# Weight-ring slot order, prefetch order and split points around the forgetting-attention value projection

A Trainium2 kernel in raw Bass, reviewed for correctness before it was run.

## The reference

~~~python
import jax, jax.numpy as jnp
from jax import lax
import numpy as np
D_MODEL = 1024
BATCH = 1
SEQ = 1024
DEPTH = 1
CHUNK = 64
PLE_DIM = 256
HEAD_DIM = 64
SWA_HEADS = 8
SWA_KV_HEADS = 2
SWA_GROUP = SWA_HEADS // SWA_KV_HEADS
WINDOW = 128
SWA_BLOCK = WINDOW
FOX_HEADS = 8
FOX_BLOCK = 128
D_FF = 4 * D_MODEL
N_BRANCH = 2
RMS_EPS = 1e-6
SWA_Q = SWA_HEADS * HEAD_DIM
SWA_KV = SWA_KV_HEADS * HEAD_DIM
FOX_W = FOX_HEADS * HEAD_DIM
GATE_W = N_BRANCH * D_MODEL
SPLIT_POINTS = tuple(np.cumsum([SWA_Q, SWA_KV, SWA_KV, FOX_W, FOX_W, FOX_W, FOX_HEADS]).tolist())
D_IN = SPLIT_POINTS[-1] + GATE_W
def alibi_slopes(n_heads):
    return jnp.asarray(np.array([2.0 ** (-8.0 * (h + 1) / n_heads) for h in range(n_heads)], dtype=np.float32))
def rms_norm(x, g):
    x32 = x.astype(jnp.float32)
    y = x32 * lax.rsqrt(jnp.mean(jnp.square(x32), axis=-1, keepdims=True) + RMS_EPS)
    return (y * g.astype(jnp.float32)).astype(x.dtype)
def sliding_window_attention(q, k, v, sinks):
    B, S = q.shape[0], q.shape[1]
    nb = S // SWA_BLOCK
    SB = SWA_BLOCK
    qb = q.reshape(B, nb, SB, SWA_KV_HEADS, SWA_GROUP, HEAD_DIM)
    kb = k.reshape(B, nb, SB, SWA_KV_HEADS, HEAD_DIM)
    vb = v.reshape(B, nb, SB, SWA_KV_HEADS, HEAD_DIM)
    def band(t):
        prev = jnp.pad(t[:, :-1], ((0, 0), (1, 0), (0, 0), (0, 0), (0, 0)))
        return jnp.concatenate([prev, t], axis=2)
    k_band, v_band = band(kb), band(vb)
    s = jnp.einsum('bnqkgd,bnskd->bnkgqs', qb, k_band).astype(jnp.float32) * (HEAD_DIM ** -0.5)
    qi = jnp.arange(SB)[:, None] + SB
    si = jnp.arange(2 * SB)[None, :]
    chunk_diff = qi // CHUNK - si // CHUNK
    band_ok = (chunk_diff >= 0) & (chunk_diff <= WINDOW // CHUNK)
    real_key = (jnp.arange(nb)[:, None, None] > 0) | (si >= SB)[None]
    mask = band_ok[None] & real_key
    slopes = alibi_slopes(SWA_HEADS).reshape(SWA_KV_HEADS, SWA_GROUP)
    alibi = -slopes[:, :, None, None] * jnp.abs(qi - si).astype(jnp.float32)
    s = jnp.where(mask[None, :, None, None], s + alibi[None, None], -jnp.inf)
    sink = jnp.broadcast_to(sinks.astype(jnp.float32).reshape(SWA_KV_HEADS, SWA_GROUP)[None, None, :, :, None, None],
                            s.shape[:-1] + (1,))
    probs = jax.nn.softmax(jnp.concatenate([s, sink], axis=-1), axis=-1)[..., :-1]
    out = jnp.einsum('bnkgqs,bnskd->bnqkgd', probs.astype(v.dtype), v_band)
    return out.reshape(B, S, SWA_Q)
def forgetting_attention(q, k, v, f_logit):
    B, S = q.shape[0], q.shape[1]
    nb = S // FOX_BLOCK
    log_f = jax.nn.log_sigmoid(f_logit.astype(jnp.float32))
    c = jnp.cumsum(log_f, axis=1)
    c_k = c.transpose(0, 2, 1)
    kh = k.transpose(0, 2, 1, 3)
    vh = v.transpose(0, 2, 1, 3)
    q_blocks = q.reshape(B, nb, FOX_BLOCK, FOX_HEADS, HEAD_DIM).transpose(1, 0, 3, 2, 4)
    c_blocks = c.reshape(B, nb, FOX_BLOCK, FOX_HEADS).transpose(1, 0, 3, 2)
    k_pos = jnp.arange(S)
    scale = HEAD_DIM ** -0.5
    def one_block(args):
        qb, cq, n = args
        s = jnp.einsum('bhqd,bhsd->bhqs', qb, kh).astype(jnp.float32) * scale
        s = s + cq[..., None] - c_k[:, :, None, :]
        q_pos = n * FOX_BLOCK + jnp.arange(FOX_BLOCK)
        s = jnp.where((k_pos[None, :] <= q_pos[:, None])[None, None], s, -jnp.inf)
        probs = jax.nn.softmax(s, axis=-1)
        return jnp.einsum('bhqs,bhsd->bhqd', probs.astype(vh.dtype), vh)
    out = lax.map(one_block, (q_blocks, c_blocks, jnp.arange(nb, dtype=jnp.int32)))
    return out.transpose(1, 0, 3, 2, 4).reshape(B, S, FOX_W)
def first_inputs(seed: int = 0) -> dict:
    key = jax.random.key(seed)
    ks = jax.random.split(key, 18)
    def dense(k, fan_in, fan_out):
        return jax.random.normal(k, (DEPTH, fan_in, fan_out), jnp.float32) * fan_in ** -0.5
    def gain(k, shape):
        return 1.0 + 0.02 * jax.random.normal(k, shape, jnp.float32)
    return {
        "x": jax.random.normal(ks[0], (BATCH, SEQ, D_MODEL), jnp.float32),
        "p": jax.random.normal(ks[1], (DEPTH, BATCH, SEQ, PLE_DIM), jnp.float32),
        "g_mix": gain(ks[2], (DEPTH, D_MODEL)),
        "w_in": dense(ks[3], D_MODEL, D_IN),
        "b_forget": 3.0 + 0.5 * jax.random.normal(ks[4], (DEPTH, FOX_HEADS), jnp.float32),
        "swa_sinks": 0.5 * jax.random.normal(ks[5], (DEPTH, SWA_HEADS), jnp.float32),
        "w_br_swa": dense(ks[6], SWA_Q, D_MODEL),
        "w_br_fox": dense(ks[7], FOX_W, D_MODEL),
        "w_mix_out": dense(ks[8], D_MODEL, D_MODEL),
        "g_mlp": gain(ks[9], (DEPTH, D_MODEL)),
        "w_ff1": dense(ks[10], D_MODEL, D_FF),
        "w_ff2": dense(ks[11], D_FF, D_MODEL),
        "g_ple": gain(ks[12], (DEPTH, D_MODEL)),
        "w_ple_gate": dense(ks[13], D_MODEL, D_MODEL),
        "w_ple_proj": dense(ks[14], PLE_DIM, D_MODEL),
        "g_final": gain(ks[15], (D_MODEL,)),
    }
def first_block(x, p, g_mix, w_in, b_forget, swa_sinks, w_br_swa, w_br_fox, w_mix_out,
              g_mlp, w_ff1, w_ff2, g_ple, w_ple_gate, w_ple_proj, g_final):
    B, S = x.shape[0], x.shape[1]
    h = x
    for i in range(DEPTH):
        u = rms_norm(h, g_mix[i])
        z = u @ w_in[i]
        q_a, k_a, v_a, q_b, k_b, v_b, f_b, gate_logits = jnp.split(z, SPLIT_POINTS, axis=-1)
        y_a = sliding_window_attention(
            q_a.reshape(B, S, SWA_HEADS, HEAD_DIM),
            k_a.reshape(B, S, SWA_KV_HEADS, HEAD_DIM),
            v_a.reshape(B, S, SWA_KV_HEADS, HEAD_DIM),
            swa_sinks[i]) @ w_br_swa[i]
        y_b = forgetting_attention(
            q_b.reshape(B, S, FOX_HEADS, HEAD_DIM),
            k_b.reshape(B, S, FOX_HEADS, HEAD_DIM),
            v_b.reshape(B, S, FOX_HEADS, HEAD_DIM),
            f_b + b_forget[i]) @ w_br_fox[i]
        gates = jax.nn.sigmoid(gate_logits).reshape(B, S, N_BRANCH, D_MODEL)
        mixed = gates[:, :, 0] * y_a + gates[:, :, 1] * y_b
        h = h + mixed @ w_mix_out[i]
        u = rms_norm(h, g_mlp[i])
        h = h + jnp.square(jax.nn.relu(u @ w_ff1[i])) @ w_ff2[i]
        ple_gate = jax.nn.sigmoid(rms_norm(h, g_ple[i]) @ w_ple_gate[i])
        h = h + ple_gate * (p[i] @ w_ple_proj[i])
    return rms_norm(h, g_final)
N_MIXERS = 2
N_POOL_LAYERS = (DEPTH + N_MIXERS - 1) // N_MIXERS
N_GLA_LAYERS = DEPTH // N_MIXERS
POOL_WIDTH = D_MODEL
POOL_WINDOWS = (2, 4, 8, 16)
POOL_GROUPS = len(POOL_WINDOWS)
POOL_GROUP_DIM = POOL_WIDTH // POOL_GROUPS
GLA_HEADS = 4
GLA_KEY_WIDTH = D_MODEL // 2
GLA_VALUE_WIDTH = D_MODEL
GLA_HEAD_K = GLA_KEY_WIDTH // GLA_HEADS
GLA_HEAD_V = GLA_VALUE_WIDTH // GLA_HEADS
GLA_GATE_RANK = 16
GLA_GATE_NORMALIZER = 16.0
GLA_IN_WIDTH = 2 * GLA_KEY_WIDTH + 2 * GLA_VALUE_WIDTH + GLA_GATE_RANK
def rms_norm_2(x, w):
    xf = x.astype(jnp.float32)
    y = xf * lax.rsqrt(jnp.mean(xf * xf, axis=-1, keepdims=True) + RMS_EPS)
    return (y * w.astype(jnp.float32)).astype(x.dtype)
def trailing_mean(u, window):
    seq = u.shape[1]
    cs = jnp.cumsum(u.astype(jnp.float32), axis=1)
    lagged = jnp.pad(cs, ((0, 0), (window, 0), (0, 0)))[:, :seq]
    count = jnp.minimum(jnp.arange(1, seq + 1), window).astype(jnp.float32)
    return ((cs - lagged) / count[None, :, None]).astype(u.dtype)
def pool_mixer(h, in_w, group_w, group_b, scale, out_w):
    b, s, _ = h.shape
    u, gate = jnp.split(h @ in_w, 2, axis=-1)
    ug = u.reshape(b, s, POOL_GROUPS, POOL_GROUP_DIM)
    pooled = jnp.stack([trailing_mean(ug[:, :, g], w) for g, w in enumerate(POOL_WINDOWS)],
                       axis=2) - ug
    mixed = jnp.einsum('bsgc,gcd->bsgd', pooled, group_w) + group_b
    y = mixed.reshape(b, s, POOL_WIDTH) * scale * jax.nn.silu(gate)
    return y @ out_w
def gla_mixer(h, in_w, gk_w, gk_b, head_norm_w, out_w):
    b, s, _ = h.shape
    n_chunks = s // CHUNK
    f32 = jnp.float32
    proj = h @ in_w
    q, k, v, gate, gk_low = jnp.split(
        proj, [GLA_KEY_WIDTH, 2 * GLA_KEY_WIDTH, 2 * GLA_KEY_WIDTH + GLA_VALUE_WIDTH,
               2 * GLA_KEY_WIDTH + 2 * GLA_VALUE_WIDTH], axis=-1)
    log_g = jax.nn.log_sigmoid((gk_low @ gk_w + gk_b).astype(f32)) / GLA_GATE_NORMALIZER
    def to_chunks(t, d):
        return t.astype(f32).reshape(b, n_chunks, CHUNK, GLA_HEADS, d)
    qc = to_chunks(q, GLA_HEAD_K) * (GLA_HEAD_K ** -0.5)
    kc = to_chunks(k, GLA_HEAD_K)
    vc = to_chunks(v, GLA_HEAD_V)
    cum = jnp.cumsum(to_chunks(log_g, GLA_HEAD_K), axis=2)
    cum_last = cum[:, :, -1:]
    e_pos, e_neg = jnp.exp(cum), jnp.exp(-cum)
    fwd = jnp.einsum('bnthk,bnshk->bnhts', qc * e_pos, kc * e_neg)
    bwd = jnp.einsum('bnthk,bnshk->bnhts', qc * e_neg, kc * e_pos)
    idx = jnp.arange(CHUNK)
    lower = idx[:, None] >= idx[None, :]
    scores = jnp.where(lower, fwd, bwd)
    o_intra = jnp.einsum('bnhts,bnshv->bnthv', scores, vc)
    q_dec = qc * e_pos
    k_dec = kc * jnp.exp(cum_last - cum)
    chunk_decay = jnp.exp(cum_last[:, :, 0])
    def step(state, inp):
        q_n, k_n, v_n, d_n = inp
        o_n = jnp.einsum('bthk,bhkv->bthv', q_n, state)
        state = state * d_n[..., None] + jnp.einsum('bthk,bthv->bhkv', k_n, v_n)
        return state, o_n
    xs = (jnp.moveaxis(q_dec, 1, 0), jnp.moveaxis(k_dec, 1, 0),
          jnp.moveaxis(vc, 1, 0), jnp.moveaxis(chunk_decay, 1, 0))
    state0 = jnp.zeros((b, GLA_HEADS, GLA_HEAD_K, GLA_HEAD_V), f32)
    _, o_inter = lax.scan(step, state0, xs)
    o = (o_intra + jnp.moveaxis(o_inter, 0, 1)).reshape(b, s, GLA_HEADS, GLA_HEAD_V)
    o = o * lax.rsqrt(jnp.mean(o * o, axis=-1, keepdims=True) + RMS_EPS) * head_norm_w.astype(f32)
    y = o.reshape(b, s, GLA_VALUE_WIDTH).astype(h.dtype) * jax.nn.silu(gate)
    return y @ out_w
def second_inputs(seed: int = 0) -> dict:
    key = jax.random.key(seed)
    ks = jax.random.split(key, 16)
    nrm = jax.random.normal
    f32 = jnp.float32
    NP, NG = N_POOL_LAYERS, N_GLA_LAYERS
    return {
        "x": nrm(ks[0], (BATCH, SEQ, D_MODEL), f32),
        "norm_w": 1.0 + 0.02 * nrm(ks[1], (DEPTH, D_MODEL), f32),
        "pool_in_w": nrm(ks[2], (NP, D_MODEL, 2 * POOL_WIDTH), f32) * D_MODEL ** -0.5,
        "pool_group_w": nrm(ks[3], (NP, POOL_GROUPS, POOL_GROUP_DIM, POOL_GROUP_DIM), f32) * POOL_GROUP_DIM ** -0.5,
        "pool_group_b": 0.02 * nrm(ks[4], (NP, POOL_GROUPS, POOL_GROUP_DIM), f32),
        "pool_scale": 1.0 + 0.1 * nrm(ks[5], (NP, POOL_WIDTH), f32),
        "pool_out_w": nrm(ks[6], (NP, POOL_WIDTH, D_MODEL), f32) * POOL_WIDTH ** -0.5,
        "gla_in_w": nrm(ks[7], (NG, D_MODEL, GLA_IN_WIDTH), f32) * D_MODEL ** -0.5,
        "gla_gk_w": nrm(ks[8], (NG, GLA_GATE_RANK, GLA_KEY_WIDTH), f32) * GLA_GATE_RANK ** -0.5,
        "gla_gk_b": 0.02 * nrm(ks[9], (NG, GLA_KEY_WIDTH), f32),
        "gla_head_norm_w": 1.0 + 0.02 * nrm(ks[10], (NG, GLA_HEAD_V), f32),
        "gla_out_w": nrm(ks[11], (NG, GLA_VALUE_WIDTH, D_MODEL), f32) * GLA_VALUE_WIDTH ** -0.5,
        "final_norm_w": 1.0 + 0.02 * nrm(ks[12], (D_MODEL,), f32),
    }
def second_block(x, norm_w, pool_in_w, pool_group_w, pool_group_b, pool_scale, pool_out_w,
              gla_in_w, gla_gk_w, gla_gk_b, gla_head_norm_w, gla_out_w, final_norm_w):
    h = x
    for i in range(DEPTH):
        normed = rms_norm_2(h, norm_w[i])
        j = i // N_MIXERS
        if i % N_MIXERS == 0:
            h = h + pool_mixer(normed, pool_in_w[j], pool_group_w[j], pool_group_b[j],
                               pool_scale[j], pool_out_w[j])
        else:
            h = h + gla_mixer(normed, gla_in_w[j], gla_gk_w[j], gla_gk_b[j],
                              gla_head_norm_w[j], gla_out_w[j])
    return rms_norm_2(h, final_norm_w)
def setup_inputs(seed=0):
    out = dict(first_inputs(seed))
    for name, value in second_inputs(seed + 1).items():
        if name != "x":
            out[name + "_2"] = value
    return out
def reference(
    x, p, g_mix, w_in, b_forget, swa_sinks, w_br_swa, w_br_fox, w_mix_out, g_mlp, w_ff1, w_ff2,
    g_ple, w_ple_gate, w_ple_proj, g_final, norm_w_2, pool_in_w_2, pool_group_w_2,
    pool_group_b_2, pool_scale_2, pool_out_w_2, gla_in_w_2, gla_gk_w_2, gla_gk_b_2,
    gla_head_norm_w_2, gla_out_w_2, final_norm_w_2,
):
    x = first_block(
        x, p, g_mix, w_in, b_forget, swa_sinks, w_br_swa, w_br_fox, w_mix_out, g_mlp, w_ff1,
        w_ff2, g_ple, w_ple_gate, w_ple_proj, g_final,
    )
    return second_block(
        x, norm_w_2, pool_in_w_2, pool_group_w_2, pool_group_b_2, pool_scale_2, pool_out_w_2,
        gla_in_w_2, gla_gk_w_2, gla_gk_b_2, gla_head_norm_w_2, gla_out_w_2, final_norm_w_2,
    )
_drawn_inputs = setup_inputs
def setup_inputs(seed=0):
    import zlib
    import numpy as np
    out = dict(_drawn_inputs(seed))
    spreads = {}
    factors = {'g_mix': 7.282,
     'swa_sinks': 8.0,
     'g_mlp': 3.03,
     'g_ple': 8.0,
     'norm_w_2': 4.33,
     'pool_group_b_2': 5.348,
     'final_norm_w_2': 2.831}
    for name, (base, spread) in spreads.items():
        noise = np.random.default_rng([zlib.crc32(name.encode()), seed]).standard_normal(out[name].shape)
        drawn = base * np.exp(spread * noise) if base else spread * noise
        out[name] = __import__('jax').numpy.asarray(drawn.astype(out[name].dtype))
    for name, factor in factors.items():
        out[name] = (out[name] * factor).astype(out[name].dtype)
    return out
~~~

## The kernel before

This version passed the check below.

Parts that the change does not touch are left out, as marked.

~~~python
from contextlib import ExitStack
import numpy as np
import concourse.bass as bass
from concourse import mybir
F32 = mybir.dt.float32
F32R = mybir.dt.float32r
ALU = mybir.AluOpType
ACT = mybir.ActivationFunctionType
P = 128
D = 1024
NT = 8
EPS = 1e-6
FAR = 1e38
K = 1024
NRING = 6
class Signal:
    def __init__(self, sem, keys, step=1, past=0):
        self.sem, self.keys, self.step, self.n = sem, list(keys), step, 0
        self.place = {k: past + step * (i + 1) for i, k in enumerate(self.keys)}
        self.end = past + step * len(self.keys)
    def of(self, *key):
        return self.sem, self.place[key]
# ... lines 23 to 35 left out
def build(nc, A, out):
    ctx = ExitStack()
    with ctx:
        def new_sem(name):
            return ctx.enter_context(nc.semaphore(name))
# ... lines 41 to 46 left out
        SIZE = 212832
        ctx.enter_context(nc.sbuf_tensor("arena", [P, SIZE // 4], F32))
# ... lines 49 to 54 left out
        CST = at("CST", o, [P, 4, 128])
        o += 2048
        INV = at("INV", o, [P, 4, 16])
        o += 256
        SM = at("SM", o, [P, 256])
        o += 1024
        OGB = o
        GB = at("GB", o, [P, D])
        o += 4096
        OH = o
        H = at("H", OH, [P, NT, D])
        OU = OH + 32 * K
        UH = at("UH", OU, [P, NT, D], F32R)
        UL = at("UL", OU + 32 * K, [P, NT, D], F32R)
        OX = OU + 64 * K
        RHL = [at(f"RHL{i}", (0, OX)[i], [P, 2, NRING, 1024], F32R) for i in range(2)]
        RH, RL = ([v[:, :, :, :][:, n, :, :] for v in RHL] for n in range(2))
        RAW = [at(f"RAW{i}", (0, OX)[i] + 24 * K, [P, NRING, 1024]) for i in range(2)]
        ident, causal, tri, ones = (CST[:, i, :] for i in range(4))
        PS = ctx.enter_context(nc.psum_tensor("PS", [P, 8, 512], F32))
        def bank(b, n=512):
            return PS[:, b, 0:n]
        small_at = [0]
        def small(n):
            a = small_at[0]
            small_at[0] += n
            assert small_at[0] <= 256
            return SM[:, a:a + n]
        x_v = A["x"].rearrange("b (t p) d -> p (b t) d", p=P)
        p_v = A["p"].rearrange("l b (t p) d -> p (l b t) d", p=P)
        out_v = out.rearrange("b (t p) d -> p (b t) d", p=P)
        def mat(name):
            v = A[name]
            while len(v.shape) > 2:
                v = v.rearrange("a b c -> (a b) c") if len(v.shape) == 3 else v.rearrange("a b c d -> (a b) c d")
            return v
        w_in, w_sa, w_fx, w_mix = mat("w_in"), mat("w_br_swa"), mat("w_br_fox"), mat("w_mix_out")
        w_f1, w_f2, w_pg, w_pp = mat("w_ff1"), mat("w_ff2"), mat("w_ple_gate"), mat("w_ple_proj")
        w_pi, w_gr, w_po = mat("pool_in_w_2"), mat("pool_group_w_2"), mat("pool_out_w_2")
        def row(name):
            v = A[name]
            if len(v.shape) == 2:
                v = v.rearrange("a b -> (a b)")
            return v.partition_broadcast(P)
        def scratch(name, shape):
            return nc.dram_tensor(f"{name}_scratch", shape, F32, kind="Internal").ap()
        gates_d, h2_d = scratch("gates", [2, 7, 4, P, 512]), scratch("h2", [P, NT, D])
        ug_d = {n: scratch(f"ug{n}", [2, P, 2048]) for n in ("B11", "B12", "B21", "B22", "T1", "T2", "T3", "T4")}
        qa_d, qb_d, kb_d = (scratch(n, [4, 2, P, D]) for n in ("qa", "qb", "kb"))
        cn_d = scratch("cn", [64, P])
        loads = []
        def load(parts, n):
            loads.append((parts, n))
            return len(loads) - 1
        def ring(i):
            if i >= N1:
                return 1, (i - N1) % NRING
            first = S_vb.idx[0]
            return 0, (i + 1) % NRING if i < first else ((4, 5, 2, 3)[i - first] if i < first + 4 else (i - first + 2) % NRING)
        def before_in_slot(i):
            return max((j for j in range(i) if ring(j) == ring(i)), default=None)
        class Slab:
            def __init__(self, idx, per, width):
                self.idx, self.per, self.width = idx, per, width
            def load_of(self, k):
                return self.idx[k // self.per]
            def at(self, k, c0, c1):
                (r, s), a = ring(self.load_of(k)), (k % self.per) * self.width
                return RH[r][:, s, a + c0:a + c1], RL[r][:, s, a + c0:a + c1]
        def slab512(w, r0, c0, nk=8):
            idx = []
            for j in range(nk // 2):
                src = w[r0 + 256 * j:r0 + 256 * j + 256, c0:c0 + 512].rearrange("(k p) c -> p k c", p=P)
                idx.append(load([(lambda s: s.rearrange("p (k c) -> p k c", k=2), src)], 1024))
            return Slab(idx, 2, 512)
        def slab256(w, r0, c0, nk=8):
            idx, step = [], min(nk, 4)
            for j in range(nk // step):
                r = r0 + P * step * j
                src = w[r:r + step * P, c0:c0 + 256].rearrange("(k p) c -> p k c", p=P)
                idx.append(load([(lambda s: s[:, 0:step * 256].rearrange("p (k c) -> p k c", k=step), src)], step * 256))
            return Slab(idx, step, 256)
        def slab_misc():
            idx = []
            for k0 in (0, 3, 6):
                nk = min(3, 8 - k0)
                rows = slice(k0 * P, (k0 + nk) * P)
                idx.append(load([
                    (lambda s, nk=nk: s[:, 0:nk * 264].rearrange("p (k c) -> p k c", k=nk)[:, :, 0:256],
                     w_in[rows, 512:768].rearrange("(k p) c -> p k c", p=P)),
                    (lambda s, nk=nk: s[:, 0:nk * 264].rearrange("p (k c) -> p k c", k=nk)[:, :, 256:264],
                     w_in[rows, 2304:2312].rearrange("(k p) c -> p k c", p=P))], nk * 264))
            return Slab(idx, 3, 264)
        S_qa = slab512(w_in, 0, 0)
        S_ms = slab_misc()
        S_qb = slab512(w_in, 0, 768)
        S_kb = slab512(w_in, 0, 1280)
        S_vb = slab512(w_in, 0, 1792)
        S_y = [(slab512(w_fx, 0, 512 * j, 4), slab512(w_sa, 0, 512 * j, 4)) for j in range(2)]
        S_mx = [slab512(w_mix, 0, 512 * j) for j in range(2)]
        N1 = len(loads)
        S_pl = [(slab512(w_pg, 0, 512 * c), slab512(w_pp, 0, 512 * c, 2)) for c in range(2)]
        S_pi = [(slab256(w_pi, 0, 256 * g), slab256(w_pi, 0, D + 256 * g), slab256(w_gr, 256 * g, 0, 2)) for g in range(4)]
        S_po = [slab512(w_po, 0, 512 * j) for j in range(2)]
        NL = len(loads)
        raw_in = [landing(f"raw_in{s}", [(i, n) for i in range(NL) if ring(i)[1] == s for n in range(len(loads[i][0]))])
                  for s in range(NRING)]
        w_high, w_low = signal("w_high", [(i,) for i in range(NL)]), signal("w_low", [(i,) for i in range(NL)])
        w_used = new_sem("w_used")
# ... lines 164 to 187 left out
        XT = [at(f"XT{i}", OX + 4096 * i, [P, D]) for i in ts]
        XM = [at(f"XM{i}", 16 * K + 4096 * i, [P, D]) for i in range(2)]
        XS = [at(f"XS{i}", OX + 48 * K + 4096 * i, [P, D]) for i in range(2)]
# ... lines 191 to 197 left out
        STG = [at(f"STG{i}", OX + 40 * K + 4096 * i, [P, 2, 512], F32R) for i in range(4)]
        kd_keys = [(h, g, r) for h in range(2) for g in range(2) for r in range(2)]
        kd_sum, kd_high, kd_low = signal("kd_sum", [(0,), (1,)]), signal("kd_high", kd_keys), signal("kd_low", kd_keys)
        KD = at("KD", OX, [P, 2, 2, D], F32R)
        VA = at("VA", OX + 16 * K, [P, NT, 2, P], F32R)
        VL = [at(f"VL{i}", OX + 27 * K + 1024 * i, [P, 136]) for i in range(2)]
        VS = [at(f"VS{i}", OX + 29 * K + 1024 * i, [P, 136]) for i in range(2)]
# ... lines 205 to 207 left out
        F, C = small(64), small(64)
        F3, C3 = F.rearrange("p (t h) -> p t h", t=NT), C.rearrange("p (t h) -> p t h", t=NT)
        FT = at("FT", OX + 24 * K, [P, 6, 64])
        CT = at("CT", OX + 26 * K, [P, P])
# ... lines 212 to 215 left out
        QS = at("QS", OH, [P, 4, D], F32R)
        BIAS = at("BIAS", OX + 48 * K, [P, 8, 256])
        T = [at(f"T{i}", OH + (16 + 4 * i) * K, [P, D]) for i in range(2)]
        PRH, PRL = (at(f"PR{n}", OH + (24 + 4 * i) * K, [P, 2, 512], F32R) for i, n in enumerate("HL"))
        OA = [at("OA0", OX + 24 * K, [P, 2, D]), at("OA1", OX + 40 * K, [P, 2, D])]
        TMP = [at(f"TMP{i}", OGB + 2048 * i, [P, 512]) for i in range(2)]
        GST = [at(f"GST{i}", OX + 32 * K + 2048 * i, [P, 512]) for i in range(4)]
# ... lines 223 to 241 left out
        SWA = window_events()
# ... lines 243 to 293 left out
        TU = at("TU", OH, [P, 4, 4, 512])
        TUL = at("TUL", OH, [P, 4, 4, 512], F32R)
        TH = block("TH", OX + 32 * K, F32R)
# ... lines 297 to 312 left out
        VB = at("VB", OH, [P, 8, NT, P], F32R)
        QK = [(at(f"Q{n}", oq, [P, D], F32R), at(f"K{n}", ok, [P, 2, D], F32R)) for n, oq, ok in (
            ("E", OX + 32 * K, OU + 56 * K), ("O", OU, OU + 4 * K), ("F", OX + 4 * K, OX + 8 * K))]
        NC = [at(f"NC{n}", on, [P, D]) for n, on in (("E", OU + 36 * K), ("O", OX + 48 * K), ("F", OX + 52 * K))]
        BAND, EYE = at("BAND", OX + 36 * K, [P, 3 * P], F32R), at("EYE", OX + 38 * K, [P, P], F32R)
        OT = OU + 16 * K
        PFH, PFL = (at(f"PF{n}", OU + 40 * K + 8 * K * i, [P, 4, 512], F32R) for i, n in enumerate("HL"))
        OB = at("OB", OX, [P, 4, D])
        FTILE = {(3, 0): 0, (3, 1): 4, (2, 0): 16, (2, 1): 8, (1, 0): 12, (1, 1): 14, (0, 0): 11, (0, 1): 19}
        TF = {k: at(f"TF{k[0]}{k[1]}", OT + v * K, [P, 256 * (k[0] + 1)]) for k, v in FTILE.items()}
# ... lines 323 to 325 left out
        OAH, OBH = (at(n, OH + 16 * K * i, [P, 4, D], F32R) for i, n in enumerate(("OAH", "OBH")))
        OBL = at("OBL", OX, [P, 4, D], F32R)
        OAL = [at("OAL0", OX + 24 * K, [P, 2, D], F32R), at("OAL1", OX + 40 * K, [P, 2, D], F32R)]
# ... lines 329 to 375 left out
        FOX = head_events()
        fox_steps = steps_of(FOX, [9 / 8 * (k + 1) for k in range(8)] + [83.5] + [83.5 + 1.25 * (k + 1) for k in range(8)] + [1e9])
        vb_keys = [(t,) for t in late_first]
        vb_sum, vb_high, vb_low = (signal(n, vb_keys) for n in ("vb_sum", "vb_high", "vb_low"))
# ... lines 380 to 396 left out
        G = [at(f"G{i}", OX + 16 * K + 4096 * i, [P, 2, 512]) for i in range(2)]
        Y = [at(f"Y{i}", OX + 48 * K + 4096 * i, [P, 2, 512]) for i in range(2)]
        GX = [[at(f"GX{i}{m}", off, [P, 2, 512]) for m, off in enumerate(offs)] for i, offs in enumerate((
# ... lines 400 to 423 left out
        UF = at("UF", OU, [P, NT, D])
        UB = {(j, k): UF[:, 4 * j:4 * j + 4, 512 * k:512 * k + 512] for j in range(2) for k in range(2)}
        w_place = [(n, dt, block(f"WB{n}{m}", OX + 8 * K * n, dt)) for m, dt in enumerate((F32, F32R)) for n in range(7)]
        w_place += [(7 + k, dt, quarter(f"WB{7 + k}{m}", OU, 1, k, dt)) for m, dt in enumerate((F32, F32R)) for k in range(2)]
        WF = {n: v for n, dt, v in w_place if dt == F32}
        WL = {n: v for n, dt, v in w_place if dt == F32R}
# ... lines 430 to 459 left out
        WH = [block(f"WH{i}", (40 * K, 32 * K)[i], F32R) for i in range(2)]
        made = [(n,) for n in range(n_steps) if not loaded(n)]
        af_high, af_low = follows(f_high, made), follows(f_inverted, made)
        AH = [quarter("AH0", OU + 32 * K, 0, 1, F32R), quarter("AH1", OU + 32 * K, 0, 0, F32R), block("AH2", 0, F32R)]
        AL = [quarter("AL0", OU + 32 * K, 1, 1, F32R), quarter("AL1", OU + 32 * K, 1, 0, F32R), block("AL2", 24 * K, F32R)]
# ... lines 465 to 497 left out
        SQ = at("SQ", 12 * K, [P, D])
        PST = at("PST", 40 * K, [P, NT, 256])
        p_in = landing("p_in", [()])
        PTH, PTL = (at(f"PLE{n}", (32 + 8 * i) * K, [P, 2, D], F32R) for i, n in enumerate("HL"))
        quarters = [(j, hf) for j in range(2) for hf in range(2)]
        p_turned, p_high, p_low = (signal(n, quarters) for n in ("p_turned", "p_high", "p_low"))
        SG = [at(f"SG{i}", 2048 * i, [P, 512]) for i in range(4)]
# ... lines 505 to 509 left out
        YH = [at(f"YH{i}", (OH, 0)[i], [P, 4, D], F32R) for i in range(2)]
        YL = [at(f"YL{i}", (OH, 0)[i] + 16 * K, [P, 4, D], F32R) for i in range(2)]
        YF = [at(f"YF{i}", (OH, 0)[i] + 16 * K, [P, 4, D]) for i in range(2)]
        PLH, PLL = (at(f"PL{n}", 32 * K + 8 * K * i, [P, 2, D], F32R) for i, n in enumerate("HL"))
        WN = [at(f"WN{i}", OX + 48 * K + 4160 * i, [P, 1040]) for i in range(2)]
# ... lines 515 to 527 left out
        RES = [at(f"RES{i}", OU + 32 * K + 4096 * i, [P, D]) for i in range(4)]
# ... lines 529 to 544 left out
        def tensor(pe):
# ... lines 546 to 565 left out
            def products(groups, ks, release=(), between=None):
                for k in ks:
                    for n, (o_ap, slab, operands, ready, sums, key) in enumerate(groups):
# ... lines 569 to 571 left out
                        (sh, sl), (mh, ml) = operands(k)
                        first, last = k == ks[0], k == ks[-1]
                        done = n == len(groups) - 1 and slab in release and (last or slab.load_of(k + 1) != ld)
                        pe.matmul(o_ap, sh, mh, start=first, stop=False)
                        pe.matmul(o_ap, sh, ml, start=False, stop=False)
                        ins = pe.matmul(o_ap, sl, mh, start=False, stop=last)
# ... lines 578 to 649 left out
            LF = FT[:, 5, :]
# ... lines 651 to 741 left out
            def heads_due(step):
                for v in fox_steps[step]:
                    head(*v)
            for t0 in (4, 0):
                for t in range(t0, t0 + 4):
                    take((t + 4) % 8, *vb_low.of(t))
                products([by_tokens(S_vb, t, (t + 4) % 8, vb_sum, (t,), lambda k: u_again[t0 // 4].all())
                          for t in range(t0, t0 + 4)], range(8),
                         () if t0 else [S_vb], None if t0 else {k: (lambda k=k: heads_due(k)) for k in range(8)})
            heads_due(8)
            def of_branch(br, slab, j, hf, b, key):
# ... lines 753 to 884 left out
        def scalar(act):
# ... lines 886 to 1009 left out
            for n in g_steps:
                for s in range(4):
# ... lines 1012 to 1016 left out
                    on.wait_ge(*gate_sum.of(n, s))
                    on.wait_ge(*(gate_out[s].of(n - 1, s) if n else t_out.all()))
                    copy(GST[s][:, :], bank(s)).then_inc(*gate_copied.up(n, s))
                    if n == 13 and s < 2:
                        on.wait_ge(*gate_sum.of(12, 3))
                        split_to(S_vb.idx[s])
            for v in swa_steps[112]:
                window(*v)
            on.wait_ge(*gate_sum.of(13, 3))
            split_to(S_vb.idx[3])
            on.wait_ge(*consts_in.of("c"))
            for s in gate_out[2:]:
                on.wait_ge(*s.all())
            copy(EYE[:, :], ident).then_inc(*band_set.up("eye"))
            copy(BAND[:, P:2 * P], causal).then_inc(*band_set.up("causal"))
            for n, (k, v) in enumerate(((0, 0.0), (2, -FAR))):
                copy(BAND[:, P * k:P * k + P], causal, bias=v, scale=0.0).then_inc(*band_set.up(("none", "all")[n]))
            def head(kind, h, u, x):
                if kind == "probs":
                    c = f_cols(h, u, x)
                    c = c if u == 3 else slice(c.start + x, c.start + x + 1)
                    tv = f_tile(h, u, x)[:, 0:f_widths(u)[x]]
                    on.wait_ge(*f_shifted.of(h, u, x if u == 3 else 1))
                    act.activation(tv, tv, ACT.Exp, bias=fnm[:, c], accum_out=fden[:, c]).then_inc(*f_expd.up(h, u, x))
                elif kind == "high":
                    m = f_turn[h, u, x]
                    on.wait_ge(*f_turned.of(h, u, x))
                    if m >= 4:
                        on.wait_ge(*f_valued.of(*f_turn_at[m - 4]))
                    else:
                        on.wait_ge(*vb_sum.of(3))
                    copy(PFH[:, m % 4, :], bank(4 + m % 2)).then_inc(*f_high.up(h, u, x))
                elif kind == "copy":
                    n = f_sums.index((h, u))
                    own, other = slice(64 * (h % 2), 64 * (h % 2) + 64), slice(64 - 64 * (h % 2), P - 64 * (h % 2))
                    on.wait_ge(*f_valued.of(h, u, u))
                    on.wait_ge(*(f_added.of(*f_sums[n - 2]) if n >= 2 else w_added.of(14 + n, 1)))
                    copy(TMP[n % 2][own, 0:256], PS[other, 6 + (4 * h + 3 - u) % 2, 0:256]).then_inc(*f_copied.up(h, u))
                elif kind == "split":
                    br, j, d = h // 4, h % 4, slice(512 * x, 512 * x + 512)
                    on.wait_ge(*(f_added.of(2 * j + 1, 0) if br else w_added.of(15, 1)))
                    on.wait_ge(*f_valued.of(h, 0, 0))
                    copy(o_hi[br][j][:, d], OB[:, j, d] if br else OA[j // 2][:, j % 2, d]).then_inc(*o_high.up(br, j, x))
            def heads_due(step):
                for n, v in enumerate(fox_steps[step]):
                    head(*v)
                    if step == 8 and n in (20, 40):
                        split_to(S_vb.idx[-1] + 2 + n // 20)
            for t0 in (4, 0):
                if t0 == 0:
                    for k in range(8):
                        if k in (1, 3):
                            split_to(S_vb.idx[-1] + 1 + k // 2)
                        heads_due(k)
                for t in range(t0, t0 + 4):
                    on.wait_ge(*vb_sum.of(t))
                    on.wait_ge(*w_valued.of(15, 1))
                    on.wait_ge(*w_added.of(15, 1))
                    copy(VB[:, :, t, 0:64], bank((t + 4) % 8).rearrange("p (h c) -> p h c", h=8)).then_inc(*vb_high.up(t))
            for n in range(8, 18):
                heads_due(n)
            for j in ts:
                if j % 4 == 3:
                    split_to(S_y[j // 4][1].idx[-1] + 4)
                for hf in range(2):
                    g = G[hf][:, :, :]
                    on.wait_ge(*g_summed.of(j, hf))
                    act.activation(g, g, ACT.Sigmoid).then_inc(*g_opened.up(j, hf))
                for hf in range(2):
                    on.wait_ge(*y_added.of(j, hf))
                    copy(UH[:, j, 512 * hf:512 * hf + 512], Y[hf][:, 0, :]).then_inc(*mix_high.up(j, hf))
            def u_copy(t):
                for q in range(2):
                    on.wait_ge(*turned.of("mlp", t, q))
                    copy(UF[:, 4 * q:4 * q + 4, P * t:P * t + P],
                         PS[:, u_bank["mlp", t, q], :].rearrange("p (k c) -> p k c", k=4)).then_inc(*u_high.up("mlp", t, q))
            def wide_high(n):
                on.wait_ge(*sums_end(n // 7))
                on.wait_ge(*(st_sum.of(n - 2, 3) if n >= 2 else mix_sum.of(n, 7)))
                copy(WH[n % 2], w_fp(n)).then_inc(*wf_high.up(n))
            def tok_high(n):
                src, ready = made_from(n)
                on.wait_ge(*ready)
                if n < 3:
                    on.wait_ge(*mix_sum.of(1, 7 if n else 3))
                else:
                    on.wait_ge(*st_sum.of(n - 3, 3))
                    if n < 10:
                        on.wait_ge(*uf_out[act_slot(n)].of(n - 3, 1))
                copy(AH[act_slot(n)], src).then_inc(*af_high.up(n))
            def first_sum(n, s):
                u, i = n // 7, n % 7
                if u % 2 or i not in (0, 2, 3):
                    return
                if u:
                    on.wait_ge(*af_low.of(7 * u - 1))
# ... lines 1113 to 1255 left out
        def vector(dve):
# ... lines 1257 to 1447 left out
            for n in g_steps:
                for k in range(8):
# ... lines 1450 to 1457 left out
                    if n == 13 and k in (3, 5):
                        split_to(S_vb.idx[k // 4])
                    for v in swa_steps[8 * n + k]:
                        window(*v)
            for v in swa_steps[112]:
                window(*v)
            split_to(S_vb.idx[3])
            def head(kind, h, u, x, step):
                if kind == "bias":
                    n, nb, sb = f_widths(u)[x], 1 if u < 2 else 2, 2 * x
                    c = 2 * ((4 * h + 3 - u) % 4) + x
                    prior = h - (2 if u >= 2 else 1)
                    if prior >= 0:
                        on.wait_ge(*f_turned.of(prior, u, u))
                    else:
                        on.wait_ge(*w_valued.of(15, 1))
                        on.wait_ge(*w_added.of(15, 1))
                        if f_slot(h, u) == 6:
                            for s in gate_out:
                                on.wait_ge(*s.all())
                        if f_slot(h, u) == 4:
                            on.wait_ge(*f_biased.of(0, 0, 1))
                    if step >= 8:
                        on.wait_ge(*vb_sum.of(3))
                    on.wait_ge(*f_scored.of(h, u, x))
                    on.wait_ge(*nc_in[place(h)].of(h))
                    dve.tensor_tensor_reduce(f_tile(h, u, x)[:, 0:n].rearrange("p (b c) -> p b c", b=nb), PS[:, sb:sb + nb, 0:n // nb],
                                             NC[place(h)][:, 0:n].rearrange("p (b c) -> p b c", b=nb), 1.0, -FAR, ALU.add, ALU.max,
                                             fmx[:, c:c + 1]).then_inc(*f_biased.up(h, u, x))
                elif kind == "inverse":
                    on.wait_ge(*f_expd.of(h, u, 0 if u < 3 else x))
                    on.wait_ge(*f_expd.of(h, u, x))
                    cc = f_cols(h, u, x)
                    dve.reciprocal(fden[:, cc], fden[:, cc]).then_inc(*f_inverted.up(h, u, x))
                elif kind == "low":
                    m = f_turn[h, u, x]
                    on.wait_ge(*f_high.of(h, u, x))
                    less(PFL[:, m % 4, :], bank(4 + m % 2), PFH[:, m % 4, :]).then_inc(*f_low.up(h, u, x))
                elif kind == "add":
                    n, own = f_sums.index((h, u)), slice(64 * (h % 2), 64 * (h % 2) + 64)
                    on.wait_ge(*f_copied.of(h, u))
                    on.wait_ge(*vb_sum.of(3))
                    on.wait_ge(*f_scored.of(0, 0, 1))
                    on.wait_ge(*f_biased.of(0, 0, 1))
                    dve.tensor_tensor(OB[own, h // 2, 256 * u:256 * u + 256], PS[own, 6 + (4 * h + 3 - u) % 2, 0:256],
                                      TMP[n % 2][own, 0:256], ALU.add).then_inc(*f_added.up(h, u))
                elif kind == "split" and h == 7:
                    d = slice(512 * x, 512 * x + 512)
                    on.wait_ge(*o_high.of(1, 3, x))
                    less(OBL[:, 3, d], OB[:, 3, d], OBH[:, 3, d]).then_inc(*o_low_end.up(1, 3, x))
            def heads_due(step):
                for n, v in enumerate(fox_steps[step]):
                    head(*v, step)
                    if step == 8 and n in (20, 40):
                        split_to(S_vb.idx[-1] + 2 + n // 20)
            for t0 in (4, 0):
                if t0 == 0:
                    for k in range(8):
                        if k in (1, 3):
                            split_to(S_vb.idx[-1] + 1 + k // 2)
                        heads_due(k)
                for t in range(t0, t0 + 4):
                    on.wait_ge(*vb_high.of(t))
                    less(VB[:, :, t, 64:P], bank((t + 4) % 8).rearrange("p (h c) -> p h c", h=8), VB[:, :, t, 0:64]).then_inc(*vb_low.up(t))
            for n in range(8, 18):
                heads_due(n)
            def gates_of(j, hf):
                on.wait_ge(*g_in[hf].of(j, 1, 1))
                if j:
                    on.wait_ge(*y_second.of(j - 1, hf))
                dve.tensor_tensor(G[hf][:, :, :], GX[hf][0][:, :, :], GX[hf][1][:, :, :], gate_of[j // 4, hf][2]).then_inc(
                    *g_summed.up(j, hf))
            gates_of(0, 0)
            gates_of(0, 1)
            for j in ts:
                if j % 4 == 3:
                    split_to(S_y[j // 4][1].idx[-1] + 4)
                for hf in range(2):
                    b, y, d = 4 * (j % 2) + hf, Y[hf], slice(512 * hf, 512 * hf + 512)
                    if j:
                        on.wait_ge(*mix_low.of(j - 1, hf))
                    on.wait_ge(*g_opened.of(j, hf))
                    on.wait_ge(*y_sum.of(j, 0, hf))
                    dve.tensor_tensor(y[:, 0, :], bank(b), G[hf][:, 0, :], ALU.mult).then_inc(*y_first.up(j, hf))
                    on.wait_ge(*y_sum.of(j, 1, hf))
                    dve.tensor_tensor(y[:, 1, :], bank(b + 2), G[hf][:, 1, :], ALU.mult).then_inc(*y_second.up(j, hf))
                    if j < 7:
                        gates_of(j + 1, hf)
                    on.wait_ge(*mix_high.of(j, hf))
                    less(UL[:, j, d], y[:, 0, :], UH[:, j, d]).then_inc(*mix_low.up(j, hf))
            def into_h(c, t, b, sums, dst, added, *key):
                d = slice(512 * c, 512 * c + 512)
                on.wait_ge(*sums)
                dve.tensor_tensor(dst[:, t, d], bank(b), dst[:, t, d], ALU.add).then_inc(*added.up(*key))
            def wide_low(n):
                on.wait_ge(*sums_end(n // 7))
                on.wait_ge(*wf_high.of(n))
                less(w_lo(n), w_fp(n), WH[n % 2]).then_inc(*wf_low.up(n))
            def tok_low(n):
                on.wait_ge(*af_high.of(n))
                less(AL[act_slot(n)], made_from(n)[0], AH[act_slot(n)]).then_inc(*af_low.up(n))
            def first_sum(n, s):
                i = n % 7
# ... lines 1561 to 1837 left out
        def gpsimd(pool):
# ... lines 1839 to 1887 left out
            zeros((5, 0), (6, 0))
            for n, step in enumerate(fox_steps):
                if n == 8:
                    on.wait_ge(*vb_sum.of(3))
# ... lines 1892 to 1930 left out
        def sync(sp):
            on = Waits(sp)
            def fetch(first, last=None):
                for i in range(first, first + 1 if last is None else last + 1):
                    r, s = ring(i)
                    if before_in_slot(i) is not None:
# ... lines 1937 to 1939 left out
            def fetch_after(slab):
                end = (NL if slab.idx[0] >= N1 else N1) - 1
                fetch(slab.idx[0] + NRING, min(slab.idx[-1] + NRING, end))
            def x_to_h(t, what):
                sp.dma_start(H[:, t, :], x_v[:, t, :]).then_inc(*x_in[t].up(what))
# ... lines 1945 to 1962 left out
            sp.dma_start(CST[:, :, :], A["c_mats"].rearrange("i p c -> p i c")).then_inc(*consts_in.up("c"))
            fetch(0)
            x_to_h(2, "norm")
            for i in range(1, 4):
                fetch(i)
                x_to_h(2 + i, "norm")
            x_to_h(6, "norm")
            x_to_h(7, "norm")
            fetch(4, 5)
            sp.dma_start(INV[:, :, :], A["c_inv"]).then_inc(*small_in.up("inv"))
            sp.dma_start(bf, row("b_forget")).then_inc(*small_in.up("bf"))
# ... lines 1974 to 2005 left out
            for v in spills[8:12]:
                spill(v)
            fetch(S_kb.idx[2], S_kb.idx[3])
            store_turned("T1")
            on.wait_ge(*used[S_qb.idx[3]])
# ... lines 2011 to 2035 left out
            for n in g_steps:
# ... lines 2037 to 2060 left out
                if n == 9:
                    fetch(S_vb.idx[0], S_vb.idx[1])
                elif n == 12:
                    fetch(S_vb.idx[2], S_vb.idx[3])
            def window_end():
                on.wait_ge(*w_valued.of(15, 1))
                on.wait_ge(*w_added.of(15, 1))
            def rows_free():
                on.wait_ge(*used[S_vb.idx[1]])
            def head_keys(h, first):
                i, j, r = place(h), h // 2, h % 2
                spilled("kb", j)
                if h == 2:
                    on.wait_ge(*used[S_vb.idx[3]])
                for part in range(2):
                    for n in range(2):
                        sp.dma_start(QK[i][1][64 * n:64 * n + 64, part, :].bitcast(F32),
                                     kb_d[j, part, 64 * r:64 * r + 64, :]).then_inc(*qk_in[i].up(h, first + 2 * part + n))
            def head_queries(h):
                i, j, r = place(h), h // 2, h % 2
                spilled("qb", j)
                if h >= 3:
                    on.wait_ge(*f_scored.of(h - 2, 0, 1))
                elif h == 2:
                    for s in gate_out:
                        on.wait_ge(*s.all())
                    on.wait_ge(*f_turned.of(0, 2, 2))
                elif h == 0:
                    window_end()
                if h:
                    rows_free()
                n = 4 if h == 2 else 0
                stack(QK[i][0], qb_d, j, r, qk_in[i], (h, n), (h, n + 1))
                if h != 2:
                    head_keys(h, 2)
            def head_sums(h):
                i = place(h)
                on.wait_ge(*cn_out.of())
                if h >= 3:
                    on.wait_ge(*f_biased.of(h - 2, 0, 1))
                elif h < 2:
                    window_end()
                if h:
                    rows_free()
                sp.dma_start(NC[i].rearrange("p (t c) -> p t c", t=NT), cn_v[h].partition_broadcast(P)).then_inc(*nc_in[i].up(h))
            def heads_due(step):
                for kind, h, _, _ in fox_steps[step]:
                    if kind == "queries":
                        head_queries(h)
                    elif kind == "sums":
                        head_sums(h)
            load_again("B11")
            head_queries(0)
            head_sums(0)
            fetch(S_vb.idx[3] + 1, S_vb.idx[3] + 2)
            for k in range(8):
                if k % 2:
                    fetch(S_vb.idx[3] + {1: 5, 3: 6, 5: 3, 7: 4}[k])
                if k == 3:
                    head_sums(1)
                    head_queries(1)
                heads_due(k)
            head_keys(2, 0)
            for n in range(8, 18):
                heads_due(n)
            def fetch_gates(i):
                j, hf = i // 2, i % 2
                a, b, _ = gate_of[j // 4, hf]
                for s in gate_out:
                    on.wait_ge(*s.all())
                for n in range(2):
                    for m, p in enumerate((a, b)):
                        sp.dma_start(GX[hf][m][:, n, :], gates_d[n, p - 1, j % 4, :, :]).then_inc(*g_in[hf].up(j, n, m))
            on.wait_ge(*f_scored.of(7, 0, 1))
            on.wait_ge(*f_turned.of(7, 1, 1))
            fetch_gates(0)
            fetch_gates(1)
            for j in ts:
                if j % 4 == 3:
                    for slab in S_y[j // 4]:
                        fetch_after(slab)
                if j < 7:
                    for hf in range(2):
                        on.wait_ge(*g_summed.of(j, hf))
                        fetch_gates(2 * j + 2 + hf)
            on.wait_ge(*y_sum.of(7, 0, 1))
            for t in ts:
                x_to_h(t, "mix")
            gain("g_mlp", "mlp")
            def raw_block(u, r):
                c, (name, where) = u // 2, raw_of(u)[r]
                i, j = int(name[1]) - 1, int(name[2]) - 1
                if u % 2 == 0:
                    src = w_f1[512 * j:512 * j + 512, D * c + 512 * i:D * c + 512 * i + 512]
                else:
                    src = w_f2[D * c + 512 * i:D * c + 512 * i + 512, 512 * j:512 * j + 512]
                sp.dma_start(WF[places[u][where]], src.rearrange("(k p) c -> p k c", p=P)).then_inc(*wb_in[r].up(u))
            on.wait_ge(*y_second.of(7, 1))
            on.wait_ge(*mix_low.of(7, 1))
            for r in range(4):
                raw_block(0, r)
            fetch_after(S_mx[0])
            def store_form(n):
                on.wait_ge(*af_low.of(n))
                for m, v in enumerate((AH, AL)):
# ... lines 2166 to 2174 left out
            for n in range(n_steps):
# ... lines 2176 to 2198 left out
                if n == 49:
                    on.wait_ge(*st_sum.of(48, 3))
                    fetch(N1, N1 + 1)
                if n == 51:
                    on.wait_ge(*st_sum.of(50, 3))
                    fetch(N1 + 2, N1 + 3)
                if n == 53:
                    on.wait_ge(*st_sum.of(52, 3))
                    fetch(N1 + 4, N1 + 5)
            on.wait_ge(*st_sum.of(54, 3))
            sp.dma_start(PST[:, :, :], p_v).then_inc(*p_in.up())
# ... lines 2210 to 2255 left out
_INS = ["x", "p", "g_mix", "w_in", "b_forget", "swa_sinks", "w_br_swa", "w_br_fox", "w_mix_out", "g_mlp", "w_ff1",
# ... lines 2257 to 2274 left out
def kernel(**inputs):
# ... lines 2276 to 2286 left out
    for key, a in arrays.items():
        args[key[3:]] = nc.dram_tensor(key, a.shape, mybir.dt.from_np(a.dtype), kind="ExternalInput").ap()
    out = nc.dram_tensor("out_0", (1, 1024, D), F32, kind="ExternalOutput").ap()
# ... lines 2290 to 2293 left out
~~~

## The change

The weight ring is renumbered so that the branch-output and mix weights follow the order in which the value-projection slots come free. The loads can then be fetched and split strictly in index order. Loads for the first branch-output half arrive and are split while the value projection still runs, instead of in the middle of the long attention step. Head 1's queries and keys are also issued ahead of its cumulative sums, since the score matmuls need them first.

~~~diff
--- before.py
+++ after.py
@@ -109,9 +109,13 @@
         def ring(i):
             if i >= N1:
                 return 1, (i - N1) % NRING
             first = S_vb.idx[0]
-            return 0, (i + 1) % NRING if i < first else ((4, 5, 2, 3)[i - first] if i < first + 4 else (i - first + 2) % NRING)
+            if i < first:
+                return 0, (i + 1) % NRING
+            if i < first + 18:
+                return 0, (4, 5, 2, 3, 0, 1)[(i - first) % NRING]
+            return 0, (i - first + 2) % NRING
         def before_in_slot(i):
             return max((j for j in range(i) if ring(j) == ring(i)), default=None)
         class Slab:
             def __init__(self, idx, per, width):
@@ -1057,16 +1061,14 @@
                     on.wait_ge(*(f_added.of(2 * j + 1, 0) if br else w_added.of(15, 1)))
                     on.wait_ge(*f_valued.of(h, 0, 0))
                     copy(o_hi[br][j][:, d], OB[:, j, d] if br else OA[j // 2][:, j % 2, d]).then_inc(*o_high.up(br, j, x))
             def heads_due(step):
-                for n, v in enumerate(fox_steps[step]):
+                for v in fox_steps[step]:
                     head(*v)
-                    if step == 8 and n in (20, 40):
-                        split_to(S_vb.idx[-1] + 2 + n // 20)
             for t0 in (4, 0):
                 if t0 == 0:
                     for k in range(8):
-                        if k in (1, 3):
+                        if k % 2:
                             split_to(S_vb.idx[-1] + 1 + k // 2)
                         heads_due(k)
                 for t in range(t0, t0 + 4):
                     on.wait_ge(*vb_sum.of(t))
@@ -1505,16 +1507,14 @@
                     d = slice(512 * x, 512 * x + 512)
                     on.wait_ge(*o_high.of(1, 3, x))
                     less(OBL[:, 3, d], OB[:, 3, d], OBH[:, 3, d]).then_inc(*o_low_end.up(1, 3, x))
             def heads_due(step):
-                for n, v in enumerate(fox_steps[step]):
+                for v in fox_steps[step]:
                     head(*v, step)
-                    if step == 8 and n in (20, 40):
-                        split_to(S_vb.idx[-1] + 2 + n // 20)
             for t0 in (4, 0):
                 if t0 == 0:
                     for k in range(8):
-                        if k in (1, 3):
+                        if k % 2:
                             split_to(S_vb.idx[-1] + 1 + k // 2)
                         heads_due(k)
                 for t in range(t0, t0 + 4):
                     on.wait_ge(*vb_high.of(t))
@@ -2114,12 +2114,12 @@
             head_sums(0)
             fetch(S_vb.idx[3] + 1, S_vb.idx[3] + 2)
             for k in range(8):
                 if k % 2:
-                    fetch(S_vb.idx[3] + {1: 5, 3: 6, 5: 3, 7: 4}[k])
+                    fetch(S_vb.idx[3] + 3 + k // 2)
                 if k == 3:
+                    head_queries(1)
                     head_sums(1)
-                    head_queries(1)
                 heads_due(k)
             head_keys(2, 0)
             for n in range(8, 18):
                 heads_due(n)
~~~

## The check

The check is the build for the chip, then a run in the instruction-level simulator with its race detector on. The run must end, and the outputs must be finite and agree with the reference within bounds. The ways it can end:

A. it passes
B. a data race: two accesses to the same memory (SBUF, PSUM or DRAM) that nothing orders, a PSUM bank conflict among them
C. a semaphore race: a wait that different increments can meet, or an increment or clear that is not ordered with a wait and can change what the wait sees
D. deadlock or hang: instructions wait on each other for ever, whether the build finds the cycle, the simulator stops, or the run times out
E. NaN or inf turns up in an output or on the way
F. wrong values: finite, but they differ from the reference by more than the check allows
G. a read of memory that was never written or still holds another tile's data, or an access out of bounds
H. the build refuses the kernel: no space, an operand or instruction that the hardware rules do not allow, or a check of the builder such as low-precision accumulation
I. the chip stops the program with an error

## The review, before the run

**Load numbers.** S_qa is 0–3, S_ms 4–6, S_qb 7–10, S_kb 11–14 and S_vb 15–18. S_y[0] is 19–22, S_y[1] 23–26, S_mx[0] 27–30 and S_mx[1] 31–34, so `N1` is 35 and `first` is 15.

**New slots.**
- Loads below 15 and loads 15–20 keep their slots.
- 21→4, 22→5, 23→2, 24→3, 25→0, 26→1.
- 27→4, 28→5, 29→2, 30→3, 31→0, 32→1.
- `i < first + 18` ends at 32, so 33→2 and 34→3, as before.

**Fetch waits.**
- In the `k % 2` loop, `S_vb.idx[3] + 3 + k // 2` gives 21, 22, 23, 24.
- Their slot predecessors are 15, 16, 17, 18. The old order 23, 24, 21, 22 had the same predecessors, so sync blocks on the same `used` values at the same places.
- At j=3, loads 25–28 follow 19–22. At j=7, loads 29–32 follow 23–26. Both match the old predecessors.
- Loads 33 and 34 now follow 29 and 30, where they followed 27 and 28. This is the only longer wait.

**Landing counts.** Each `raw_in[s]` lists its loads in ascending index, and the fetches per slot also ascend: slot 4 is 15, 21, 27; slot 5 is 16, 22, 28; slot 2 is 17, 23, 29, 33; slot 3 is 18, 24, 30, 34. `before_in_slot` puts the previous load's use before the next transfer, so no two of these loads share a count while in flight.

**Split order.** `w_high` and `w_low` count by load index. Both engines now split 19, 20, 21, 22 at k = 1, 3, 5, 7. `split_to(S_y[j // 4][1].idx[-1] + 4)` then covers 23–26 and 27–30. Nothing is skipped, and PE's thresholds still hold.

**Deadlock at the new split points.**
- At k=5, ScalarE needs load 21. Sync fetches it at k=1 after `used[15]`, which PE gives after its k=1 products.
- At k=7, ScalarE needs load 22, which follows `used[16]` after PE's k=3 products.
- PE needs only head work of those earlier steps, which ScalarE and VectorE have already passed. VectorE waits only for the matching `w_high`.

**Swapped head calls.** Both `head_queries(1)` and `head_sums(1)` include `rows_free()`. The `window_end()` and `cn_out` waits were already passed by head 0 in the same sync stream. The two use separate landings (`qk_in`, `nc_in`), so the swap removes no guard on UH rows or the BIAS area.

**Ring memory reused later.** RH slot s is at 4K·s and RL slot s at 24K + 4K·s.
- `WH[0]` at 40K covers RL slots 4 and 5, now last holding 27 and 28 rather than 29 and 30. All four belong to S_mx[0], and `wide_high(0)` waits for `mix_sum.of(0, 7)`.
- `WH[1]` at 32K covers slots 2 and 3, still last holding 33 and 34, guarded by `mix_sum.of(1, 7)`.
- `AH2` and `AL2` cover slots 0 and 1, still 31 and 32.
- `XM` at 16K covers RH slots 4 and 5, which still finish with S_mx[0].
- The return to `(i - first + 2) % NRING` at 33 preserves these guards.

**Earlier RH writes.** RH slots 4 and 5 are now written at k=5 and k=7, where the old code left them idle until j=3. No visible buffer sits at 16K–24K in that window. `GX` has hidden offsets, but the waits on `f_scored.of(7, 0, 1)` and `f_turned.of(7, 1, 1)` fit storage over attention tiles, not the ring.

**Numerics and shapes.** The split arithmetic, operands and matmul order do not change. `Slab.at` takes its slot from the same `ring`.

**Least trusted place.** The later fetch of 33 and 34 meets hidden mix code. PE can finish the first mix half with loads 27–30, which are split by j=7, and with inputs that ScalarE and VectorE completed in the j loop. Sync has already issued the residual loads. The extra wait is therefore a stall and closes no cycle.

Chances: A 87%, B 4%, C 1%, D 5%, E 0.5%, F 1%, G 0.5%, H 0.5%, I 0.5%.

Forecast: A

## The result

The version passed the check.

## An earlier try

An earlier version of this change failed with a data race:

~~~text
RaceCondition: Single-core race (core 0)
WRITE(XM0_68) without proper synchronization with prior op READ(RHL0_56) which is PE instruction #3602, but this WRITE is only synchronized with PE instructions through #3589.
Prior Instruction I-4404 :  PE Matmult out=[dt.float32@PS_set+512:[[4096, 128], [1, 512]]] in=[dt.float32r@RHL0_56_set+4096:[[12288, 128], [1, 512]], dt.float32r@UH_54_set+4224:[[8192, 128], [1, 128]]] start_tensor_calc=False stop_tensor_calc=False tile_size=(128, 128) tile_position=(0, 0) 
Current Instruction I-10951 : ACT Activation wait:S[mix_sum]>=8 out=[dt.float32@XM0_68_set:[[1024, 128], [1, 1024]], dt.float32@SM_51_set:[[256, 128], [1, 1]]] in=[dt.float32@H_53_set:[[8192, 128], [1, 1024]], 0, 1, 0] func=ActivationFunctionType.Square  update:S[squared]++1
~~~

From that version to this one:

~~~diff
--- before.py
+++ after.py
@@ -106,19 +106,21 @@
         def load(parts, n):
             loads.append((parts, n))
             return len(loads) - 1
         def ring(i):
             if i >= N1:
                 return 1, (i - N1) % NRING
             first = S_vb.idx[0]
             if i < first:
                 return 0, (i + 1) % NRING
-            return 0, (4, 5, 2, 3)[i - first] if i < first + 4 else (0, 1, 4, 5, 2, 3)[(i - first - 4) % NRING]
+            if i < first + 18:
+                return 0, (4, 5, 2, 3, 0, 1)[(i - first) % NRING]
+            return 0, (i - first + 2) % NRING
         def before_in_slot(i):
             return max((j for j in range(i) if ring(j) == ring(i)), default=None)
         class Slab:
             def __init__(self, idx, per, width):
                 self.idx, self.per, self.width = idx, per, width
             def load_of(self, k):
                 return self.idx[k // self.per]
             def at(self, k, c0, c1):
                 (r, s), a = ring(self.load_of(k)), (k % self.per) * self.width
~~~

## Which parts matter

Each of these was run through the same check:

- the change without its part at lines 113 to 113 (from `return 0, (i + 1) % NRING if i < first else ((4, 5, 2, 3)[i - first] i`) of the kernel before: passed the check
- the change without its part at lines 1061 to 1064 (from `for n, v in enumerate(fox_steps[step]):`) of the kernel before: passed the check
- the change without its part at lines 1068 to 1068 (from `if k in (1, 3):`) of the kernel before: deadlocked ("DeadlockException: Deadlock detected! / simulate(): machine quiescent with 44 timeline(s) still parked — deadlock: /   core 0 I-10440: parked on DeviceAcquire { device: Engine { engine: Activation, component: WAIT_STAGE }, role: OTHER, parts: DeviceParts { mask: 65535, mode: 0 } }")

## Why

**What decides it.** An earlier try differs from this version only in `ring`, and only for two loads. Its `(0, 1, 4, 5, 2, 3)[(i - first - 4) % NRING]` gives loads 19–32 the same slots as `(4, 5, 2, 3, 0, 1)[(i - first) % NRING]`. Only loads 33 and 34 differ: slots 4 and 5 there, slots 2 and 3 here. The cutoff `if i < first + 18` (33) does this. Without it the same tuple would send 33 to index 18 % 6 = 0, which is slot 4 again.

**Why slot 4 was wrong for load 33.** `XM` sits at 16K, which is the high half of slot 4 (4K × 4), and `XM1` at 20K is slot 5. The race message shows a Square into `XM0` whose own wait is `S[mix_sum]>=8`. The PE read it collides with is at element 4096 of `RHL0`, which is slot 4. Its other operand, `UH` + 4224, is row 4, column 128, so k = 4 and tokens from 128. With two rows per load, k = 4 is a slab's third load, and the third load of S_mx[1] is 33.

`mix_sum.of(n, 7)` in `wide_high` suggests that 8 is the end of the first half of the mix product. Loads 27–30 are read by then; 33 and 34 are not. In this version slot 4 ends with 27 and slot 5 with 28, both in S_mx[0], so the wait covers them. Loads 33 and 34 end in slots 2 and 3, where `WH[1]` at 32K lands after `mix_sum.of(1, 7)`.

**Fetch order.** Loads 21–24 take slots 4, 5, 2, 3, whose earlier loads are 15–18. `fetch(S_vb.idx[3] + 3 + k // 2)` therefore meets the same predecessors at the same steps as the old order 23, 24, 21, 22. Each slot still receives ascending indices, as its `raw_in[s]` counts them.

**Split order.** ScalarE writes the high part of a load and VectorE subtracts it for the low part, so both streams must split a load at compatible places. Here both split 19–22 at k = 1, 3, 5, 7.

The run that kept `if k in (1, 3):` on ScalarE deadlocked. With its step-8 splits also gone, ScalarE next splits in its j loop, at j = 3. Before that, at j = 0, it waits for `g_summed.of(0, hf)`. VectorE signals this in `gates_of(0, 0)` and `gates_of(0, 1)`, which lie after its own k loop. At k = 5 VectorE wants the high part of load 21, which ScalarE makes only at j = 3. So VectorE waits for ScalarE and ScalarE for VectorE. The body of `split_to` is left out, and the message does not name the semaphore on which ScalarE was parked; it may have stopped earlier.

**What was not load-bearing.**
- Keeping ScalarE's step-8 splits passed. They ask for 21 and 22, already split at k = 5 and 7.
- Keeping the old `ring` with the new fetch and split order also passed. The renumbering is therefore not needed for correctness in this check; any gain in time is not shown.

**Not settled.** The swap of `head_queries(1)` and `head_sums(1)`, the VectorE part alone, and the old fetch order under the new `ring` were not run. Loads 33 and 34 now follow 29 and 30 instead of 27 and 28, and the cost of that later fetch is not shown.

## On a chip

The pass does not show that the split float32r products round on silicon as they do in the simulator, nor that the new order is faster there; nothing shown settles either. The Trainium skill's page "DMA: Bandwidth & Descriptors" says that transfers on one queue are not ordered and that only the full completion count means the data has landed, so a chip run too rests on the per-slot counts in `raw_in` and the `fetch` waits.

## The review in hindsight

The forecast was right. The deciding step was the check of what is later laid over the ring: "`XM` at 16K covers RH slots 4 and 5, which still finish with S_mx[0]", followed by "The return to `(i - first + 2) % NRING` at 33 preserves these guards". That is the two-load difference on which the earlier try failed.

The split check also held. It placed 19–22 at k = 1, 3, 5, 7 on both engines, and the run that kept `if k in (1, 3):` on ScalarE, so that the two engines no longer agreed, deadlocked.

The `XM` line quotes no wait. The code that writes `XM` is left out, so the review could not have done so. Its least trusted place was the later fetch of 33 and 34, argued as a stall. The pass shows no cycle there, although the tail of the slot map was the more delicate property.

## What to carry to other kernels

When a ring's slot order is permuted, list the last load of every slot and compare it with the wait of each buffer that later takes over those bytes. Checking only that each load follows its predecessor misses this: the earlier try differed in the last two loads alone and raced. When two engines each do half of a split, move the split point in both streams together; here, loads 21 and 22 split at k = 5 and 7 on VectorE but not before j = 3 on ScalarE ended in a deadlock.
